# A change to a kernel

A Trainium2 kernel in raw Bass. Each change is traced through the code before it is run; then its result is given, and at the end why.

## The inputs

From the reference program:

~~~python
D_MODEL = 1024
BATCH = 1
SEQ = 1024
DEPTH = 1
N_MEM = 256
EPS = 1e-6
NEG_INF = -1e30
Q_BLOCK = 128
MLA_HEADS = 8
MLA_NOPE = 64
MLA_ROPE = 32
MLA_V = 64
MLA_Q_RANK = 256
MLA_KV_RANK = 128
ROPE_THETA = 10000.0
NSA_HEADS = 8
NSA_KV_GROUPS = 2
NSA_HD = 64
CMP_LEN = 32
CMP_STRIDE = 16
CMP_HIDDEN = 128
SLC_LEN = 64
SLC_TOPK = 16
WIN = 512
FORCE_SCORE = 1e9
REL_BUCKETS = 32
REL_MAX_EXACT = 16
REL_MAX_DIST = 512
MEM_HEADS = 4
MEM_HD = 64
N_EXPERTS = 32
TOP_K = 4
D_FF = 1024
SWIGLU_LIMIT = 7.0
SWIGLU_ALPHA = 1.702
MOE_BLOCK = 128
D_MIX = MLA_HEADS * MLA_V + NSA_HEADS * NSA_HD
IN_SPLIT_SIZES = (MLA_Q_RANK, MLA_KV_RANK, MLA_ROPE, NSA_HEADS * NSA_HD) + (NSA_KV_GROUPS * NSA_HD,) * 6 + (3 * NSA_HEADS,)
IN_COLS = sum(IN_SPLIT_SIZES)
kernel_name = "hymba_mla_nsa_t5bias_memxattn_gptoss_moe"
~~~

The reference program's inputs, by name, type and shape:

~~~text
x: float32 [1, 1024, 1024]
mem: float32 [1, 256, 1024]
g_attn_norm: float32 [1, 1024]
w_in: float32 [1, 1024, 1720]
g_cq: float32 [1, 256]
w_uq: float32 [1, 256, 768]
g_ckv: float32 [1, 128]
w_ukv: float32 [1, 128, 1024]
g_q_mla: float32 [1, 96]
g_k_mla: float32 [1, 96]
cmp_k_pos: float32 [1, 32, 64]
cmp_k_w1: float32 [1, 32, 64, 128]
cmp_k_w2: float32 [1, 128, 64]
cmp_v_pos: float32 [1, 32, 64]
cmp_v_w1: float32 [1, 32, 64, 128]
cmp_v_w2: float32 [1, 128, 64]
g_q_nsa: float32 [1, 64]
g_k_nsa: float32 [1, 64]
rel_table: float32 [32, 8]
g_out_mla: float32 [1, 512]
g_out_nsa: float32 [1, 512]
w_out: float32 [1, 1024, 1024]
g_mem_norm: float32 [1, 1024]
g_mem_src: float32 [1, 1024]
w_mq: float32 [1, 1024, 256]
w_mkv: float32 [1, 1024, 512]
g_mq: float32 [1, 64]
g_mk: float32 [1, 64]
w_mo: float32 [1, 256, 1024]
g_moe_norm: float32 [1, 1024]
router_w: float32 [1, 1024, 32]
router_b: float32 [1, 32]
w_gate_up: float32 [1, 32, 1024, 2048]
b_gate_up: float32 [1, 32, 2048]
w_down: float32 [1, 32, 1024, 1024]
b_down: float32 [1, 32, 1024]
~~~

## The kernel

This version passes the check below. Parts that the changes do not touch are left out, as marked.

~~~python
from contextlib import ExitStack
import numpy as np
import concourse.bass as bass
from concourse import mybir
F32 = mybir.dt.float32
U32 = mybir.dt.uint32
I32 = mybir.dt.int32
ALU = mybir.AluOpType
ACT = mybir.ActivationFunctionType
AX = mybir.AxisListType
P = 128
D = 1024
S = 1024
NT = S // P
KD = D // P
EPS = 1e-6
NEG = -1e30
HM, NOPE, ROPE, VD = 8, 64, 32, 64
QK = NOPE + ROPE
QR, KVR = 256, 128
HN, G, HD = 8, 2, 64
HPG = HN // G
CMP_LEN, CMP_STRIDE, CMP_HID = 32, 16, 128
NCMP = (S - CMP_LEN) // CMP_STRIDE + 1
WIN = 512
BUCKETS, MAX_EXACT, MAX_DIST = 32, 16, 512
N_MEM, MH, MHD = 256, 4, 64
NE, TOPK, FF = 32, 4, 1024
LIMIT, ALPHA = 7.0, 1.702
IN_COLS = 1720
PCH = 430
C_CQ, C_CKV, C_KR, C_Q = 0, 256, 384, 416
C_KC, C_VC, C_KS, C_VS, C_KW, C_VW, C_GT = 928, 1056, 1184, 1312, 1440, 1568, 1696
REV = S + P
PASS = 256
# ... lines 36 to 38 left out
CREDIT = 8
def give_credit(eng, sems):
    for s in sems:
        eng.sem_inc(s, CREDIT)
class Chain:
    def __init__(self, eng, sem, turn=0, per=0):
        self.eng, self.sem, self.base, self.per, self.n = eng, sem, turn * per, per, 0
    def __call__(self, ins):
        ins.then_inc(self.sem, 1)
        self.n += 1
        self.eng.wait_ge(self.sem, CREDIT + self.base + self.n)
    def end(self):
        assert self.n == self.per, (self.n, self.per)
def bcast(ap, shape):
    return ap.to_broadcast(shape)
def hold(eng, sem):
    eng.sem_inc(sem)
class Env:
    pass
def add_tools(nc, e, ctx):
    e.sb = lambda n, s, d=F32: ctx.enter_context(nc.sbuf_tensor(n, s, d))
    e.sems, e.plain_sems = [], []
    def sem(name):
        e.sems.append(nc.alloc_semaphore(name=name))
        return e.sems[-1]
    def dma_sem(name):
        e.plain_sems.append(nc.alloc_semaphore(name=name))
        return e.plain_sems[-1]
    def clear_all():
        nc.clear_and_free_semaphores(e.sems + e.plain_sems)
# ... lines 69 to 71 left out
    e.sem = sem
    e.ps = ctx.enter_context(nc.psum_tensor("ps" + str(nc.next_id()), [P, 8, 512], F32))
    return e.sb, e.sem, e.ps
def stage_setup(nc, e):
    with ExitStack() as ctx:
        sb, sem, ps = add_tools(nc, e, ctx)
# ... lines 78 to 83 left out
        ident = sb("ident_s", [P, P])
        s_in, s_tab, s_rows, s_rowsum = sem("u_in"), sem("u_table"), sem("u_rows"), sem("u_row_done")
        s_out = sem("u_rev_stored")
        with nc.Block() as block:
            @block.gpsimd
            def _(pool):
                give_credit(pool, e.sems)
            @block.sync
            def _(sp):
# ... lines 93 to 95 left out
                sp.dma_start(ident[:, :], e.c_ident).then_inc(s_in, 16)
# ... lines 97 to 103 left out
            def _(dve):
                dve.memset(table[:, :], 0.0).then_inc(s_tab, 1)
                dve.wait_ge(s_in, CREDIT + 16 * 6)
                for k, neg in enumerate((negrow, negwin)):
                    dve.wait_ge(s_rows, CREDIT + k + 1)
                    dve.tensor_tensor(rev[:, k, :].rearrange("h (c n) -> h c n", c=3), ps[0:HN + 1, 0:3, 0:REV // 3],
                                      neg[:, :].rearrange("h (c n) -> h c n", c=3), ALU.add).then_inc(s_rowsum, 1)
# ... lines 111 to 114 left out
            def _(pe):
# ... lines 116 to 123 left out
                for half in range(2):
                    for j in range(8):
                        n = half * 8 + j
                        mm = pe.transpose(ps[:, 4 + n // 4, (n % 4) * NE:(n % 4 + 1) * NE],
                                          bgu[:, 2 * P * j + half:2 * P * (j + 1):2], ident[0:NE, 0:NE])
                mm.then_inc(s_rows, 1)
def stage_project(nc, e):
    with ExitStack() as ctx:
        sb, sem, ps = add_tools(nc, e, ctx)
        def pair(name, shape):
            return [sb(name + str(b), shape) for b in range(2)]
        w_in = sb("w_in", [P, KD, IN_COLS])
        w_uq = sb("w_uq", [P, 2, HM * QK])
        w_ukv = sb("w_ukv", [P, HM * (NOPE + VD)])
        ident = sb("ident_a", [P, P])
        g_x = sb("g_x", [P, KD])
        g_c = sb("g_c", [P, 3])
        g_qk = sb("g_qk", [P, 2 * HM, QK])
        g_qn = sb("g_qn", [P, HD])
        g_kn = sb("g_kn", [P, HD])
        inv_d = sb("inv_d", [P, 14])
        post = sb("post", [P, 14])
        post2 = sb("post2", [P, 16])
        eps = sb("eps_a", [P, 1])
        x = pair("x_a", [P, D])
        trig = pair("trig", [P, ROPE])
        sq = sb("sq_a", [P, IN_COLS])
        st = pair("st_a", [P, 4])
        xn = pair("xn_a", [P, D])
        hT = pair("hT_a", [P, KD, P])
        pr = pair("pr", [P, IN_COLS])
        st1 = pair("st1", [P, 14])
        cn = pair("cn", [P, 384])
        cT = pair("cT", [P, 3, P])
        qk = pair("qk", [P, 2 * HM, QK])
        sqk = sq[:, 0:2 * HM * QK].rearrange("p (h d) -> p h d", d=QK)
        st2 = pair("st2", [P, 16])
        ra = pair("ra", [P, 4, 2 * HM, 16])
        v_m = pair("v_m", [P, HM, VD])
        nq = pair("nq", [P, 768])
# ... lines 164 to 189 stand in the diff
                for dst, src in ((ident[:, :], e.c_ident), (w_in[:, :, :], e.w_in[0].rearrange("(k p) n -> p k n", p=P)),
                                 (w_uq[:, :, :], e.w_uq[0].rearrange("(k p) n -> p k n", p=P)), (w_ukv[:, :], e.w_ukv[0]),
                                 (inv_d[:, :], e.c_inv_d.partition_broadcast(P)), (post[:, :], e.c_post.partition_broadcast(P)),
                                 (post2[:, :], e.c_post2.partition_broadcast(P)),
                                 (g_qn[:, :], e.g_q_nsa[0].partition_broadcast(P)), (g_kn[:, :], e.g_k_nsa[0].partition_broadcast(P))):
                    sp.dma_start(dst, src).then_inc(s_w, 16)
                    n += 1
                for i in range(2 * HM):
                    sp.dma_start(g_qk[:, i, :], (e.g_q_mla if i < HM else e.g_k_mla)[0].partition_broadcast(P)).then_inc(s_w, 16)
                    n += 1
                with nc.allow_non_contiguous_dma("gain columns, once"):
                    for dst, src in ((g_x[:, :], e.g_attn_norm[0].rearrange("(k p) -> p k", p=P)),
                                     (g_c[:, 0:2], e.g_cq[0].rearrange("(k p) -> p k", p=P)),
                                     (g_c[:, 2:3], e.g_ckv[0].rearrange("(k p) -> p k", p=P))):
                        sp.dma_start(dst, src).then_inc(s_w, 16)
# ... lines 205 to 412 stand in the diff
        ident = sb("ident_c", [P, P])
        kcT = sb("kcT_all", [HD, 2, G, S])
        w1 = sb("w1", [HD, 2, CMP_LEN, CMP_HID])
        w2 = sb("w2", [CMP_HID, 2, HD])
        pos = sb("pos", [CMP_LEN, 2, HD])
        posT = sb("posT", [HD, 2, CMP_LEN])
        pb = sb("pb", [CMP_HID, 2])
        gk = sb("gk", [P, HD])
        eps = sb("eps_c", [P, 1])
        u = sb("u", [CMP_HID, 2, G * NCMP])
        hid = sb("hid", [CMP_HID, 2, G * NCMP])
        cc = sb("cc", [NCMP, 2 * G, HD])
        sq = sb("sq_c", [NCMP, G, HD])
        st = sb("st_c", [NCMP, G])
        kT = sb("kT_c", [HD, G, NCMP])
        s_in, s_ps, s_dv, s_act, s_out = (sem("c_" + n) for n in ("in", "pe", "dve", "act", "stored"))
        with nc.Block() as block:
            @block.gpsimd
            def _(pool):
                give_credit(pool, e.sems)
            @block.sync
            def _(sp):
                sp.dma_start(ident[:, :], e.c_ident).then_inc(s_in, 16)
                sp.dma_start(gk[:, :], e.g_k_nsa[0].partition_broadcast(P)).then_inc(s_in, 16)
                for i in range(2):
                    for g in range(G):
                        sp.dma_start(kcT[:, i, g, :], e.d_cn[i, g * HD:(g + 1) * HD, :]).then_inc(s_in, 16)
                for i, (a, b, c) in enumerate(((e.cmp_k_w1, e.cmp_k_w2, e.cmp_k_pos), (e.cmp_v_w1, e.cmp_v_w2, e.cmp_v_pos))):
                    sp.dma_start(w1[:, i, :, :], a[0].rearrange("l d f -> d l f")).then_inc(s_in, 16)
                    sp.dma_start(w2[:, i, :], b[0]).then_inc(s_in, 16)
                    sp.dma_start(pos[:, i, :], c[0]).then_inc(s_in, 16)
                sp.wait_ge(s_dv, CREDIT + 11)
                sp.dma_start(e.d_ck.rearrange("g d n -> d g n"), kT[:, :, :]).then_inc(s_out, 16)
                sp.dma_start(e.d_cv.rearrange("g n d -> n g d"), cc[:, G:, :]).then_inc(s_out, 16)
                sp.wait_ge(s_out, CREDIT + 32)
            @block.tensor
            def _(pe):
                pe.wait_ge(s_in, CREDIT + 16 * 12)
                for i in range(2):
                    mm = pe.transpose(ps[0:HD, 0, i * CMP_LEN:(i + 1) * CMP_LEN], pos[:, i, :], ident[0:CMP_LEN, 0:CMP_LEN])
# ... lines 453 to 467 left out
                for g in range(G):
                    mm = pe.transpose(ps[0:HD, 6, g * P:g * P + NCMP], cc[:, g, :], ident[0:NCMP, 0:NCMP])
                mm.then_inc(s_ps, 1)
            @block.scalar
            def _(act):
# ... lines 473 to 476 left out
                act.activation(st[:, :], st[:, :], ACT.Sqrt, bias=eps[0:NCMP, 0:1], scale=1.0 / HD).then_inc(s_act, 1)
            @block.vector
            def _(dve):
                n = [0]
                def step(ins):
                    ins.then_inc(s_dv, 1)
                    n[0] += 1
                    dve.wait_ge(s_dv, CREDIT + n[0])
                step(dve.memset(eps[:, :], EPS))
# ... lines 486 to 488 left out
                for i in range(2):
                    step(dve.tensor_copy(pb[:, i:i + 1], ps[:, 3 + i, 0:1]))
                    step(dve.tensor_scalar(u[:, i, :], ps[:, 1 + i, 0:G * NCMP], pb[:, i:i + 1], None, ALU.add))
# ... lines 492 to 494 left out
                step(dve.tensor_tensor(sq[:, :, :], cc[:, 0:G, :], cc[:, 0:G, :], ALU.mult))
                step(dve.tensor_reduce(st[:, :], sq[:, :, :], AX.X, ALU.add))
                dve.wait_ge(s_act, CREDIT + 3)
                dve.reciprocal(st[:, :], st[:, :]).then_inc(s_act, 1)
                dve.wait_ge(s_act, CREDIT + 4)
                dve.tensor_tensor(cc[:, 0:G, :], cc[:, 0:G, :], bcast(st[:, :].unsqueeze(2), [NCMP, G, HD]), ALU.mult).then_inc(s_act, 1)
                dve.wait_ge(s_act, CREDIT + 5)
                step(dve.tensor_tensor(cc[:, 0:G, :], cc[:, 0:G, :], bcast(gk[0:NCMP, :].unsqueeze(1), [NCMP, G, HD]), ALU.mult))
                dve.wait_ge(s_ps, CREDIT + 4)
                step(dve.tensor_copy(kT[:, :, :], ps[0:HD, 6, 0:G * P].rearrange("p (g n) -> p g n", g=G)[:, :, 0:NCMP]))
def stage_attend(nc, e):
# ... lines 506 to 520 left out
    with ExitStack() as ctx:
        sb, sem, ps = add_tools(nc, e, ctx)
        plain = e.dma_sem
        ident = sb("ident_t", [P, P])
# ... lines 525 to 531 left out
        gates = sb("gates", [P, NT, HN, 3])
# ... lines 533 to 541 left out
        s_s, s_m, s_p, s_o, s_y, s_dch = (plain("t_" + n) for n in ("scores", "max", "probs", "out", "y", "dve_chain"))
        s_oT, s_back = plain("t_out_copied"), plain("t_out_rows")
# ... lines 544 to 562 left out
        with nc.Block() as block:
# ... lines 564 to 567 left out
            def _(sp):
                def load_mla(hp):
# ... lines 570 to 572 left out
                    sp.dma_start(qm[:, k, :, :], e.d_qm[2 * hp:2 * hp + 2].rearrange("h d n -> d h n")).then_inc(s_lm[k], 16)
                    sp.dma_start(km[:, k, :, :], e.d_km[2 * hp:2 * hp + 2].rearrange("h d n -> d h n")).then_inc(s_lm[k], 16)
                    for h in range(2):
                        sp.dma_start(vm[:, k, h, :, :], e.d_vm[2 * hp + h].rearrange("(t p) d -> p t d", p=P)).then_inc(s_lm[k], 16)
                def load_nsa(hp):
                    k, g = hp % 2, hp // 2
                    sp.dma_start(qn[:, k, :], e.d_qn_flat[2 * hp:2 * hp + 2].rearrange("h d n -> (h d) n")).then_inc(s_ln[k], 16)
                    for h in range(2):
                        half = slice(h * HD, (h + 1) * HD)
                        sp.dma_start(kn[half, k, :, :], e.d_kn[:, g * HD:(g + 1) * HD, :].rearrange("w d n -> d w n")).then_inc(s_ln[k], 16)
                        sp.dma_start(ck[half, k, :], e.d_ck[g]).then_inc(s_ln[k], 16)
                        sp.dma_start(strip[:, k, h, :], e.bias_rows(0, 2 * hp + h, 0, S)).then_inc(s_ln[k], 16)
                        sp.dma_start(wstrip[:, k, h, :], e.bias_rows(1, 2 * hp + h, S - WIN - P, WIN + P)).then_inc(s_ln[k], 16)
                        sp.dma_start(vn[:, k, h, :, :], e.d_vn[h][g].rearrange("(t p) d -> p t d", p=P)).then_inc(s_ln[k], 16)
# ... lines 587 to 614 left out
            def _(pe):
                def scores(u):
# ... lines 617 to 623 left out
                    for piece, c0, w in pieces(u):
                        if piece >= 2:
                            pe.wait_ge(s_m, 2 * (piece - 1))
                        for h in range(2):
                            half = slice(h * HD, (h + 1) * HD)
                            out = ps[:, 2 * (piece % 2) + h, 0:w]
                            cols = slice(lo + c0, lo + c0 + w)
                            rows = slice(q * P, (q + 1) * P)
# ... lines 632 to 694 left out
            def _(act):
                def copies(u, g):
                    for h in range(2):
                        if by_scalar(h, g) and g < TURNS[u + 1] - TURNS[u]:
                            dst, src = copy_probs(act, u, h, g)
                            act.activation(dst, src, ACT.Copy).then_inc(s_cp[h], 1)
                def exps(u):
                    k, n = u % DEPTH, parts(u)
                    w = width(*UNITS[u][1:])
                    for h in range(2):
                        act.wait_ge(s_m, 2 * (FIRST[u + 1] - 1) + h + 1)
                        act.activation(sc[:, k, h, 0:w], sc[:, k, h, 0:w], ACT.Exp, bias=nm[:, k, h, n - 1:n], scale=-1.0,
                                       accum_out=rs[:, k, h:h + 1]).then_inc(s_p, 1)
# ... lines 708 to 722 left out
            def _(dve):
# ... lines 724 to 744 left out
                def copies(u, g):
                    for h in range(2):
                        if not by_scalar(h, g) and g < TURNS[u + 1] - TURNS[u]:
                            dst, src = copy_probs(dve, u, h, g)
# ... lines 749 to 752 left out
                def finish(u):
                    hp, b, q = UNITS[u]
                    k = u % DEPTH
                    stored, y = (s_ym, ym) if b == "m" else (s_yn, yn)
# ... lines 757 to 787 left out
def stage_memory(nc, e):
    with ExitStack() as ctx:
        sb, sem, ps = add_tools(nc, e, ctx)
        MT = N_MEM // P
        ident = sb("ident_m", [P, P])
        w = sb("w_mkv", [P, KD, 2 * MH * MHD])
        gx, gk = sb("gx_m", [P, KD]), sb("gk_m", [P, MHD])
        eps = sb("eps_m", [P, 1])
        m, mn, sq = sb("m", [P, MT, D]), sb("mn", [P, D]), sb("sq_m", [P, D])
        st, sk = sb("st_m", [P, 2]), sb("sk_m", [P, MH])
# ... lines 798 to 873 left out
def stage_mix(nc, e):
    with ExitStack() as ctx:
        sb, sem, ps = add_tools(nc, e, ctx)
        NX = NT
        ident, before, ones = sb("ident_x", [P, P]), sb("before", [P, P]), sb("ones", [P, P])
# ... lines 879 to 883 left out
        eps = sb("eps_x", [P, 1])
# ... lines 885 to 891 left out
        pr, pT = sb("pr_x", [P, MH, N_MEM]), sb("pT_x", [P, 2 * MH, P])
# ... lines 893 to 899 left out
        s_y, s_x = [sem(f"x_y{i}") for i in range(2)], [sem(f"x_x{i}") for i in range(NX)]
# ... lines 901 to 1064 left out
                        dve.tensor_tensor(halves(x[:, a % NX, :]), ps[:, 2:4, :], halves(x[:, a % NX, :]), ALU.add).then_inc(m["x1"], 1)
# ... lines 1066 to 1094 left out
                        dve.tensor_tensor(halves(x[:, c % NX, :]), ps[:, 0:2, :], halves(x[:, c % NX, :]), ALU.add).then_inc(m["x2"], 1)
# ... lines 1096 to 1209 left out
        sb, sem, ps = add_tools(nc, e, ctx)
# ... lines 1211 to 1259 left out
def stage_experts(nc, e):
    with ExitStack() as ctx:
        sb, sem, ps = add_tools(nc, e, ctx)
        NCH = 4
        JD = FF // P
        ident = sb("ident_e", [P, P])
        wg = sb("wg", [P, NCH, KD, 512])
        wd = e.w_rows[:, :, :].rearrange("p (c k) n -> p c k n", k=2)
        src, dst = sb("src", [P, 2, 2], U32), sb("dst", [P, 2, 2], U32)
        xg, xT = sb("xg", [P, 2, D]), sb("xT_e", [P, KD, PASS])
        bias = sb("bias", [P, 16])
# ... lines 1271 to 1273 left out
        s_id, s_src, s_dst, s_xT, s_xTc, s_xset = (sem("e_" + n) for n in
            ("ident", "source_rows", "target_rows", "rowsT", "rowsT_copied", "rows_set"))
        s_x, s_st = e.dma_sem("e_rows"), e.dma_sem("e_stored")
        s_wg = [sem(f"e_wg{c}") for c in range(NCH)]
        s_wd = [sem(f"e_wd{c}") for c in range(NCH)]
        s_gu, s_g, s_up, s_sig, s_a, s_down, s_y, s_sd, s_dch = (sem("e_" + n) for n in
            ("gate_up", "gate", "up", "sigmoid", "act", "down", "y", "scatter_done", "dve_chain"))
# ... lines 1281 to 1509 left out
        e.d_qm, e.d_km, e.d_vm = d("d_qm", [HM, QK, S]), d("d_km", [HM, QK, S]), d("d_vm", [HM, S, VD])
        e.d_qn_flat = d("d_qn", [HN, HD, S])
        e.d_qn = [e.d_qn_flat[p::2] for p in range(2)]
        e.d_kn, e.d_cn = d("d_kn", [2, G * HD, S]), d("d_cn", [2, G * HD, S])
        e.d_vn = [d("d_vs", [G, S, HD]), d("d_vw", [G, S, HD])]
        e.d_gt = d("d_gt", [S, HN * 3])
# ... lines 1516 to 1540 left out
    half = ROPE // 2
# ... lines 1542 to 1570 left out
    e.x, e.mem, e.g_attn_norm, e.w_in, e.g_cq, e.w_uq = (dram[n] for n in 'x mem g_attn_norm w_in g_cq w_uq'.split())
    e.g_ckv, e.w_ukv, e.g_q_mla, e.g_k_mla, e.cmp_k_pos, e.cmp_k_w1 = (dram[n] for n in 'g_ckv w_ukv g_q_mla g_k_mla cmp_k_pos cmp_k_w1'.split())
# ... lines 1573 to 1577 left out
    e.c_ones, e.c_trig, e.c_inv_d, e.c_post, e.c_post2, e.c_cvalid = (dram[n] for n in 'c_ones c_trig c_inv_d c_post c_post2 c_cvalid'.split())
# ... lines 1579 to 1583 left out
~~~

## The check

Each version is built for the chip and then run in the instruction-level simulator with its race detector on. The run must end, and the outputs must be finite and agree with the reference within bounds. A version can fail by a data race, a semaphore race, a deadlock, NaN or inf, wrong values, a read of memory that it has not written, or a refusal by the build. The simulator fills memory that was never written with NaN and refuses most reads of bytes that still belong to an earlier tile.

## Change 1, to the kernel above

~~~diff
--- before.py
+++ after.py
@@ -164,26 +164,26 @@
         gt = pair("gt", [P, 24])
         qkT = pair("qkT", [QK, 2 * HM, P])
         nT = pair("nT", [P, 8, P])
-        s_w, s_ssq, s_std, s_xn, s_xT, s_hT = (sem("a_" + n) for n in ("weights", "ssq", "std", "xn", "xT", "hT"))
-        s_pr, s_prA, s_prD, s_st1, s_std1, s_cn, s_cT, s_cTd = (sem("a_" + n) for n in ("proj", "projA", "projD", "st1", "std1", "cn", "cT", "cTd"))
-        s_up, s_upA, s_upD, s_st2, s_std2, s_nq, s_qk, s_gt = (sem("a_" + n) for n in ("up", "upA", "upD", "st2", "std2", "nq", "qk", "gates"))
-        s_oT, s_oTA, s_oTD, s_st, s_dch, s_ach = (sem("a_" + n) for n in ("outT", "outTA", "outTD", "stored", "dve_chain", "act_chain"))
-        s_qkg, s_ra, s_ro, s_eps = sem("a_qkg"), sem("a_ra"), sem("a_ro"), sem("a_eps")
+        s_w = e.dma_sem("a_weights")
+        names = lambda *ns: (e.dma_sem("a_" + n) for n in ns)
+        s_eps, s_ssq, s_std, s_xn, s_xT, s_hT = names("eps", "ssq", "std", "xn", "xT", "hT")
+        s_pr, s_prA, s_prD, s_st1, s_std1, s_cn, s_cT, s_cTd = names("proj", "projA", "projD", "st1", "std1", "cn", "cT", "cTd")
+        s_up, s_upA, s_upD, s_st2, s_std2, s_nq, s_gt = names("up", "upA", "upD", "st2", "std2", "nq", "gates")
+        s_n, s_q, s_nT, s_qA, s_qD, s_qkg, s_ra, s_ro, s_qk = names("turned_n", "turned_q", "nT", "qkTA", "qkTD", "qkg", "ra", "ro", "qk")
+        s_dch = e.dma_sem("a_dve_chain")
+        s_st = [e.dma_sem(f"a_stored{b}") for b in range(2)]
         s_x, s_trig = e.dma_sem("a_x"), e.dma_sem("a_trig")
-        DVE_A = 17
         with nc.Block() as block:
             @block.gpsimd
             def _(pool):
-                give_credit(pool, e.sems)
-                with pool.Fori(0, NT // 2) as u:
-                    pool.wait_ge(s_xn, CREDIT + 2 * u)
-                    hold(pool, e.pool_passed)
-                    for b in range(2):
-                        pool.dma_start(x[b][:, :], e.x[0, bass.ds((2 * u + b) * P, P), :]).then_inc(s_x, 16)
-                    pool.wait_ge(s_qk, CREDIT + 2 * u)
-                    hold(pool, e.pool_passed)
-                    for b in range(2):
-                        pool.dma_start(trig[b][:, :], e.c_trig[bass.ds((2 * u + b) * P, P), :]).then_inc(s_trig, 16)
+                for t in range(0, NT):
+                    b, rows = t % 2, slice(t * P, (t + 1) * P)
+                    if t >= 2:
+                        pool.wait_ge(s_xn, t - 1)
+                    pool.dma_start(x[b][:, :], e.x[0, rows, :]).then_inc(s_x, 16)
+                    if t >= 2:
+                        pool.wait_ge(s_qk, t - 1)
+                    pool.dma_start(trig[b][:, :], e.c_trig[rows, :]).then_inc(s_trig, 16)
             @block.sync
             def _(sp):
                 n = 0
@@ -205,208 +205,230 @@
                         n += 1
                 assert n == 28
                 sp.dma_start(e.d_bias.rearrange("h p n -> p h n"), bass.AP(e.d_rev.tensor, 0, [[0, P], [REV, 2 * (HN + 1)], [1, REV]])).then_inc(e.rev_copied, 16)
-                with sp.Fori(0, NT // 2) as u:
-                    for b in range(2):
-                        t = 2 * u + b
-                        rows = bass.ds(t * P, P)
-                        sp.wait_ge(s_upD, CREDIT + t + 1)
-                        sp.dma_start(e.d_vm[:, rows, :].rearrange("h p d -> p h d"), v_m[b][:, :, :]).then_inc(s_st, 16)
-                        sp.wait_ge(s_gt, CREDIT + t + 1)
-                        sp.dma_start(e.d_gt[rows, :], gt[b][:, :]).then_inc(s_st, 16)
-                        for i, c in enumerate((C_VS, C_VW)):
-                            sp.dma_start(e.d_vn[i][:, rows, :].rearrange("g p d -> p g d"),
-                                         pr[b][:, c:c + 128].rearrange("p (g d) -> p g d", d=HD)).then_inc(s_st, 16)
-                    for b in range(2):
-                        t = 2 * u + b
-                        rows = bass.ds(t * P, P)
-                        sp.wait_ge(s_oTA, CREDIT + t + 1)
-                        sp.wait_ge(s_oTD, CREDIT + t + 1)
-                        hold(sp, e.sp_passed)
-                        sp.dma_start(e.d_qm[:, :, rows].rearrange("h d p -> d h p"), qkT[b][:, 0:HM, :]).then_inc(s_st, 16)
-                        sp.dma_start(e.d_km[:, :, rows].rearrange("h d p -> d h p"), qkT[b][:, HM:, :]).then_inc(s_st, 16)
-                        for par in range(2):
-                            sp.dma_start(e.d_qn[par][:, :, rows].rearrange("j d p -> d j p"), nT[b][HD * par:HD * (par + 1), 0:4, :]).then_inc(s_st, 16)
-                        sp.dma_start(e.d_kn[:, :, rows].rearrange("w d p -> d w p"), nT[b][:, 4:6, :]).then_inc(s_st, 16)
-                        sp.dma_start(e.d_cn[:, :, rows].rearrange("w d p -> d w p"), nT[b][:, 6:8, :]).then_inc(s_st, 16)
-                sp.wait_ge(s_st, CREDIT + 160 * NT)
+                for t in range(NT):
+                    b, rows = t % 2, slice(t * P, (t + 1) * P)
+                    sp.wait_ge(s_prA, t + 1)
+                    sp.wait_ge(s_prD, t + 1)
+                    for i, c in enumerate((C_VS, C_VW)):
+                        sp.dma_start(e.d_vn[i][:, rows, :].rearrange("g p d -> p g d"),
+                                     pr[b][:, c:c + 128].rearrange("p (g d) -> p g d", d=HD)).then_inc(s_st[b], 16)
+                    sp.wait_ge(s_upD, t + 1)
+                    sp.dma_start(e.d_vm[:, rows, :].rearrange("h p d -> p h d"), v_m[b][:, :, :]).then_inc(s_st[b], 16)
+                    sp.wait_ge(s_gt, t + 1)
+                    sp.dma_start(e.d_gt[rows, :], gt[b][:, :]).then_inc(s_st[b], 16)
+                    sp.wait_ge(s_nT, t + 1)
+                    for par in range(2):
+                        sp.dma_start(e.d_qn[par][:, :, rows].rearrange("j d p -> d j p"), nT[b][HD * par:HD * (par + 1), 0:4, :]).then_inc(s_st[b], 16)
+                    sp.dma_start(e.d_kn[:, :, rows].rearrange("w d p -> d w p"), nT[b][:, 4:6, :]).then_inc(s_st[b], 16)
+                    sp.dma_start(e.d_cn[:, :, rows].rearrange("w d p -> d w p"), nT[b][:, 6:8, :]).then_inc(s_st[b], 16)
+                    sp.wait_ge(s_qA, t + 1)
+                    sp.wait_ge(s_qD, t + 1)
+                    sp.dma_start(e.d_qm[:, :, rows].rearrange("h d p -> d h p"), qkT[b][:, 0:HM, :]).then_inc(s_st[b], 16)
+                    sp.dma_start(e.d_km[:, :, rows].rearrange("h d p -> d h p"), qkT[b][:, HM:, :]).then_inc(s_st[b], 16)
+                for b in range(2):
+                    sp.wait_ge(s_st[b], 160 * (NT // 2))
             @block.scalar
             def _(act):
-                act.wait_ge(s_w, CREDIT + 16 * 28)
-                act.wait_ge(s_eps, CREDIT + 1)
-                with act.Fori(0, NT // 2) as u:
-                    ch = Chain(act, s_ach, u, 2)
-                    act.wait_ge(s_x, 32 * u + 32)
-                    hold(act, e.act_passed)
-                    for b in range(2):
-                        t = 2 * u + b
-                        act.wait_ge(s_std1, CREDIT + t - 1)
-                        act.activation(xn[b][:, :], x[b][:, :], ACT.Square, accum_out=st[b][:, 0:1]).then_inc(s_ssq, 1)
-                        act.wait_ge(s_ssq, CREDIT + t + 1)
-                        act.activation(st[b][:, 1:2], st[b][:, 0:1], ACT.Sqrt, bias=eps[:, 0:1], scale=1.0 / D).then_inc(s_std, 1)
-                    for b in range(2):
-                        t = 2 * u + b
-                        act.wait_ge(s_pr, CREDIT + t + 1)
-                        act.wait_ge(s_st, CREDIT + 320 * u)
-                        act.activation(pr[b][:, 0:2 * PCH].rearrange("p (c n) -> p c n", c=2), ps[:, 4 * b:4 * b + 2, 0:PCH], ACT.Copy).then_inc(s_prA, 1)
-                    for b in range(2):
-                        t = 2 * u + b
-                        act.wait_ge(s_st1, CREDIT + t + 1)
-                        act.activation(st1[b][:, :], st1[b][:, :], ACT.Sqrt, bias=eps[:, 0:1]).then_inc(s_std1, 1)
-                    for b in range(2):
-                        t = 2 * u + b
-                        act.wait_ge(s_up, CREDIT + t + 1)
-                        act.activation(qk[b][:, 0:HM, :].rearrange("p (c n) d -> p c (n d)", c=2), ps[:, 4 * b:4 * b + 2, 0:4 * QK], ACT.Copy).then_inc(s_upA, 1)
-                        act.wait_ge(s_prD, CREDIT + t + 1)
-                        ch(act.activation(gt[b][:, :], pr[b][:, C_GT:C_GT + 24], ACT.Sigmoid))
-                    for b in range(2):
-                        t = 2 * u + b
-                        act.wait_ge(s_st2, CREDIT + t + 1)
-                        act.activation(st2[b][:, :], st2[b][:, :], ACT.Sqrt, bias=eps[:, 0:1], scale=1.0 / QK).then_inc(s_std2, 1)
-                    for b in range(2):
-                        t = 2 * u + b
-                        act.wait_ge(s_oT, CREDIT + 4 * u + 1 + b)
-                        act.activation(nT[b][:, :, :].rearrange("p (c n) d -> p c (n d)", c=2), ps[:, 4 * b:4 * b + 2, :], ACT.Copy).then_inc(s_gt, 1)
-                    for b in range(2):
-                        t = 2 * u + b
-                        act.wait_ge(s_oT, CREDIT + 4 * u + 3 + b)
-                        act.activation(qkT[b][:, 0:HM, :].rearrange("p (c n) d -> p c (n d)", c=2), ps[0:QK, 4 * b:4 * b + 2, :], ACT.Copy).then_inc(s_oTA, 1)
-                    ch.end()
+                def spread(t):
+                    b = t % 2
+                    act.wait_ge(s_x, 16 * t + 16)
+                    if t >= 2:
+                        act.wait_ge(s_xT, t - 1)
+                    act.activation(xn[b][:, :], x[b][:, :], ACT.Square, accum_out=st[b][:, 0:1]).then_inc(s_ssq, 1)
+                    act.wait_ge(s_ssq, t + 1)
+                    act.activation(st[b][:, 1:2], st[b][:, 0:1], ACT.Sqrt, bias=eps[:, 0:1], scale=1.0 / D).then_inc(s_std, 1)
+                def rest(t):
+                    b = t % 2
+                    act.wait_ge(s_st1, t + 1)
+                    act.activation(st1[b][:, :], st1[b][:, :], ACT.Sqrt, bias=eps[:, 0:1]).then_inc(s_std1, 1)
+                    act.wait_ge(s_up, t + 1)
+                    act.activation(qk[b][:, 0:HM, :].rearrange("p (c n) d -> p c (n d)", c=2), ps[:, 4 * b:4 * b + 2, 0:4 * QK], ACT.Copy).then_inc(s_upA, 1)
+                    act.wait_ge(s_st2, t + 1)
+                    act.activation(st2[b][:, :], st2[b][:, :], ACT.Sqrt, bias=eps[:, 0:1], scale=1.0 / QK).then_inc(s_std2, 1)
+                    act.wait_ge(s_prD, t + 1)
+                    act.activation(gt[b][:, :], pr[b][:, C_GT:C_GT + 24], ACT.Sigmoid).then_inc(s_gt, 1)
+                    act.wait_ge(s_n, t + 1)
+                    act.activation(nT[b][:, :, :].rearrange("p (c n) d -> p c (n d)", c=2), ps[:, 4 * b:4 * b + 2, :], ACT.Copy).then_inc(s_nT, 1)
+                    act.wait_ge(s_q, t + 1)
+                    act.activation(qkT[b][:, 0:HM, :].rearrange("p (c n) d -> p c (n d)", c=2), ps[0:QK, 4 * b:4 * b + 2, :], ACT.Copy).then_inc(s_qA, 1)
+                act.wait_ge(s_w, 16 * 28)
+                act.wait_ge(s_eps, 1)
+                spread(0)
+                spread(1)
+                for t in range(NT):
+                    b = t % 2
+                    act.wait_ge(s_pr, t + 1)
+                    if t >= 2:
+                        act.wait_ge(s_st[b], 160 * (t // 2))
+                    act.activation(pr[b][:, 0:2 * PCH].rearrange("p (c n) -> p c n", c=2), ps[:, 4 * b:4 * b + 2, 0:PCH], ACT.Copy).then_inc(s_prA, 1)
+                    if t + 2 < NT:
+                        spread(t + 2)
+                    rest(t)
             @block.vector
             def _(dve):
+                n = [0]
+                def ch(ins):
+                    ins.then_inc(s_dch, 1)
+                    n[0] += 1
+                    dve.wait_ge(s_dch, n[0])
+                def rows_of(t):
+                    b = t % 2
+                    dve.wait_ge(s_std, t + 1)
+                    ch(dve.reciprocal(st[b][:, 2:3], st[b][:, 1:2]))
+                    dve.tensor_scalar(xn[b][:, :], x[b][:, :], st[b][:, 2:3], None, ALU.mult).then_inc(s_xn, 1)
+                def columns_of(t):
+                    b = t % 2
+                    for c in range(2):
+                        dve.wait_ge(s_xT, t + 1)
+                        dve.tensor_tensor(hT[b][:, 4 * c:4 * c + 4, :], ps[:, 4 * b + c, :].rearrange("p (n d) -> p n d", d=P),
+                                          bcast(g_x[:, 4 * c:4 * c + 4].unsqueeze(2), [P, 4, P]), ALU.mult).then_inc(s_hT, 1)
+                def spreads(t):
+                    b = t % 2
+                    dve.wait_ge(s_pr, t + 1)
+                    if t >= 2:
+                        dve.wait_ge(s_st[b], 160 * (t // 2))
+                    dve.tensor_copy(pr[b][:, 2 * PCH:].rearrange("p (c n) -> p c n", c=2), ps[:, 4 * b + 2:4 * b + 4, 0:PCH]).then_inc(s_prD, 1)
+                    dve.wait_ge(s_prD, t + 1)
+                    dve.wait_ge(s_prA, t + 1)
+                    ch(dve.tensor_tensor(sq[:, :], pr[b][:, :], pr[b][:, :], ALU.mult))
+                    ch(dve.tensor_reduce(st1[b][:, 0:1], sq[:, C_CQ:C_CQ + QR], AX.X, ALU.add))
+                    ch(dve.tensor_reduce(st1[b][:, 1:2], sq[:, C_CKV:C_CKV + KVR], AX.X, ALU.add))
+                    ch(dve.tensor_reduce(st1[b][:, 2:10], sq[:, C_Q:C_Q + 512].rearrange("p (h d) -> p h d", d=HD), AX.X, ALU.add))
+                    ch(dve.tensor_reduce(st1[b][:, 10:12], sq[:, C_KS:C_KS + 128].rearrange("p (h d) -> p h d", d=HD), AX.X, ALU.add))
+                    ch(dve.tensor_reduce(st1[b][:, 12:14], sq[:, C_KW:C_KW + 128].rearrange("p (h d) -> p h d", d=HD), AX.X, ALU.add))
+                    dve.tensor_tensor(st1[b][:, :], st1[b][:, :], inv_d[:, :], ALU.mult).then_inc(s_st1, 1)
+                def rest(t):
+                    b = t % 2
+                    dve.wait_ge(s_std1, t + 1)
+                    ch(dve.reciprocal(st1[b][:, :], st1[b][:, :]))
+                    ch(dve.tensor_tensor(st1[b][:, :], st1[b][:, :], post[:, :], ALU.mult))
+                    ch(dve.tensor_scalar(cn[b][:, 0:QR], pr[b][:, C_CQ:C_CQ + QR], st1[b][:, 0:1], None, ALU.mult))
+                    dve.tensor_scalar(cn[b][:, QR:], pr[b][:, C_CKV:C_CKV + KVR], st1[b][:, 1:2], None, ALU.mult).then_inc(s_cn, 1)
+                    dve.wait_ge(s_cT, t + 1)
+                    dve.tensor_tensor(cT[b][:, :, :], ps[:, 4 * b + 3, 0:384].rearrange("p (n d) -> p n d", d=P),
+                                      bcast(g_c[:, :].unsqueeze(2), [P, 3, P]), ALU.mult).then_inc(s_cTd, 1)
+                    for dst, src, r, m in ((0, C_Q, 2, 8), (512, C_KS, 10, 2), (640, C_KW, 12, 2)):
+                        d3 = nq[b][:, dst:dst + m * HD].rearrange("p (h d) -> p h d", d=HD)
+                        dve.tensor_tensor(d3, pr[b][:, src:src + m * HD].rearrange("p (h d) -> p h d", d=HD),
+                                          bcast(st1[b][:, r:r + m].unsqueeze(2), [P, m, HD]), ALU.mult).then_inc(s_nq, 1)
+                    dve.wait_ge(s_nq, 4 * t + 3)
+                    ch(dve.tensor_tensor(nq[b][:, 0:512].rearrange("p (h d) -> p h d", d=HD), nq[b][:, 0:512].rearrange("p (h d) -> p h d", d=HD),
+                                         bcast(g_qn[:, :].unsqueeze(1), [P, 8, HD]), ALU.mult))
+                    dve.tensor_tensor(nq[b][:, 512:].rearrange("p (h d) -> p h d", d=HD), nq[b][:, 512:].rearrange("p (h d) -> p h d", d=HD),
+                                      bcast(g_kn[:, :].unsqueeze(1), [P, 4, HD]), ALU.mult).then_inc(s_nq, 1)
+                    dve.wait_ge(s_up, t + 1)
+                    kv = ps[:, 4 * b + 2:4 * b + 4, :].rearrange("p c (n d) -> p c n d", d=NOPE + VD)
+                    ch(dve.tensor_copy(qk[b][:, HM:, 0:NOPE].rearrange("p (c n) d -> p c n d", c=2), kv[:, :, :, 0:NOPE]))
+                    dve.tensor_copy(v_m[b][:, :, :].rearrange("p (c n) d -> p c n d", c=2), kv[:, :, :, NOPE:]).then_inc(s_upD, 1)
+                    ch(dve.tensor_copy(qk[b][:, HM:, NOPE:], bcast(pr[b][:, C_KR:C_KR + ROPE].unsqueeze(1), [P, HM, ROPE])))
+                    dve.wait_ge(s_upA, t + 1)
+                    ch(dve.tensor_tensor(sqk, qk[b][:, :, :], qk[b][:, :, :], ALU.mult))
+                    dve.tensor_reduce(st2[b][:, :], sqk, AX.X, ALU.add).then_inc(s_st2, 1)
+                    dve.wait_ge(s_std2, t + 1)
+                    ch(dve.reciprocal(st2[b][:, :], st2[b][:, :]))
+                    ch(dve.tensor_tensor(st2[b][:, :], st2[b][:, :], post2[:, :], ALU.mult))
+                    ch(dve.tensor_tensor(qk[b][:, :, :], qk[b][:, :, :], bcast(st2[b][:, :].unsqueeze(2), [P, 16, QK]), ALU.mult))
+                    dve.tensor_tensor(qk[b][:, :, :], qk[b][:, :, :], g_qk[:, :, :], ALU.mult).then_inc(s_qkg, 1)
+                    dve.wait_ge(s_qkg, t + 1)
+                    dve.wait_ge(s_trig, 16 * t + 16)
+                    x1, x2 = qk[b][:, :, NOPE:NOPE + 16], qk[b][:, :, NOPE + 16:]
+                    cos, sin = (bcast(trig[b][:, a:a + 16].unsqueeze(1), [P, 16, 16]) for a in (0, 16))
+                    for m, (half, factor) in enumerate(((x1, cos), (x2, sin), (x2, cos), (x1, sin))):
+                        dve.tensor_tensor(ra[b][:, m, :, :], half, factor, ALU.mult).then_inc(s_ra, 1)
+                    dve.wait_ge(s_ra, 4 * t + 4)
+                    dve.tensor_tensor(x1, ra[b][:, 0, :, :], ra[b][:, 1, :, :], ALU.subtract).then_inc(s_ro, 1)
+                    dve.tensor_tensor(x2, ra[b][:, 2, :, :], ra[b][:, 3, :, :], ALU.add).then_inc(s_qk, 1)
+                    dve.wait_ge(s_q, t + 1)
+                    dve.tensor_copy(qkT[b][:, HM:, :].rearrange("p (c n) d -> p c (n d)", c=2), ps[0:QK, 4 * b + 2:4 * b + 4, :]).then_inc(s_qD, 1)
                 dve.memset(eps[:, :], EPS).then_inc(s_eps, 1)
-                dve.wait_ge(s_w, CREDIT + 16 * 28)
-                with dve.Fori(0, NT // 2) as u:
-                    ch = Chain(dve, s_dch, u, 2 * DVE_A)
-                    for b in range(2):
-                        t = 2 * u + b
-                        dve.wait_ge(s_std, CREDIT + t + 1)
-                        ch(dve.reciprocal(st[b][:, 2:3], st[b][:, 1:2]))
-                        dve.tensor_scalar(xn[b][:, :], x[b][:, :], st[b][:, 2:3], None, ALU.mult).then_inc(s_xn, 1)
-                    for b in range(2):
-                        t = 2 * u + b
-                        dve.wait_ge(s_xT, CREDIT + t + 1)
-                        dve.wait_ge(s_pr, CREDIT + t - 1)
-                        dve.tensor_tensor(hT[b][:, :, :].rearrange("p (c n) d -> p c n d", c=2), ps[:, 4 * b:4 * b + 2, :].rearrange("p c (n d) -> p c n d", d=P),
-                                          bcast(g_x[:, :].rearrange("p (c n) -> p c n", c=2).unsqueeze(3), [P, 2, 4, P]), ALU.mult).then_inc(s_hT, 1)
-                    for b in range(2):
-                        t = 2 * u + b
-                        dve.wait_ge(s_pr, CREDIT + t + 1)
-                        dve.wait_ge(s_st, CREDIT + 320 * u)
-                        dve.tensor_copy(pr[b][:, 2 * PCH:].rearrange("p (c n) -> p c n", c=2), ps[:, 4 * b + 2:4 * b + 4, 0:PCH]).then_inc(s_prD, 1)
-                        dve.wait_ge(s_prD, CREDIT + t + 1)
-                        dve.wait_ge(s_prA, CREDIT + t + 1)
-                        ch(dve.tensor_tensor(sq[:, :], pr[b][:, :], pr[b][:, :], ALU.mult))
-                        ch(dve.tensor_reduce(st1[b][:, 0:1], sq[:, C_CQ:C_CQ + QR], AX.X, ALU.add))
-                        ch(dve.tensor_reduce(st1[b][:, 1:2], sq[:, C_CKV:C_CKV + KVR], AX.X, ALU.add))
-                        ch(dve.tensor_reduce(st1[b][:, 2:10], sq[:, C_Q:C_Q + 512].rearrange("p (h d) -> p h d", d=HD), AX.X, ALU.add))
-                        ch(dve.tensor_reduce(st1[b][:, 10:12], sq[:, C_KS:C_KS + 128].rearrange("p (h d) -> p h d", d=HD), AX.X, ALU.add))
-                        ch(dve.tensor_reduce(st1[b][:, 12:14], sq[:, C_KW:C_KW + 128].rearrange("p (h d) -> p h d", d=HD), AX.X, ALU.add))
-                        dve.tensor_tensor(st1[b][:, :], st1[b][:, :], inv_d[:, :], ALU.mult).then_inc(s_st1, 1)
-                    for b in range(2):
-                        t = 2 * u + b
-                        dve.wait_ge(s_std1, CREDIT + t + 1)
-                        ch(dve.reciprocal(st1[b][:, :], st1[b][:, :]))
-                        ch(dve.tensor_tensor(st1[b][:, :], st1[b][:, :], post[:, :], ALU.mult))
-                        ch(dve.tensor_scalar(cn[b][:, 0:QR], pr[b][:, C_CQ:C_CQ + QR], st1[b][:, 0:1], None, ALU.mult))
-                        dve.tensor_scalar(cn[b][:, QR:], pr[b][:, C_CKV:C_CKV + KVR], st1[b][:, 1:2], None, ALU.mult).then_inc(s_cn, 1)
-                    for b in range(2):
-                        t = 2 * u + b
-                        dve.wait_ge(s_cT, CREDIT + t + 1)
-                        dve.tensor_tensor(cT[b][:, :, :], ps[:, 4 * b + 3, 0:384].rearrange("p (n d) -> p n d", d=P),
-                                          bcast(g_c[:, :].unsqueeze(2), [P, 3, P]), ALU.mult).then_inc(s_cTd, 1)
-                        for dst, src, r, n in ((0, C_Q, 2, 8), (512, C_KS, 10, 2), (640, C_KW, 12, 2)):
-                            d3 = nq[b][:, dst:dst + n * HD].rearrange("p (h d) -> p h d", d=HD)
-                            dve.tensor_tensor(d3, pr[b][:, src:src + n * HD].rearrange("p (h d) -> p h d", d=HD),
-                                              bcast(st1[b][:, r:r + n].unsqueeze(2), [P, n, HD]), ALU.mult).then_inc(s_nq, 1)
-                        dve.wait_ge(s_nq, CREDIT + 4 * t + 3)
-                        ch(dve.tensor_tensor(nq[b][:, 0:512].rearrange("p (h d) -> p h d", d=HD), nq[b][:, 0:512].rearrange("p (h d) -> p h d", d=HD),
-                                             bcast(g_qn[:, :].unsqueeze(1), [P, 8, HD]), ALU.mult))
-                        dve.tensor_tensor(nq[b][:, 512:].rearrange("p (h d) -> p h d", d=HD), nq[b][:, 512:].rearrange("p (h d) -> p h d", d=HD),
-                                          bcast(g_kn[:, :].unsqueeze(1), [P, 4, HD]), ALU.mult).then_inc(s_nq, 1)
-                    for b in range(2):
-                        t = 2 * u + b
-                        dve.wait_ge(s_up, CREDIT + t + 1)
-                        kv = ps[:, 4 * b + 2:4 * b + 4, :].rearrange("p c (n d) -> p c n d", d=NOPE + VD)
-                        ch(dve.tensor_copy(qk[b][:, HM:, 0:NOPE].rearrange("p (c n) d -> p c n d", c=2), kv[:, :, :, 0:NOPE]))
-                        dve.tensor_copy(v_m[b][:, :, :].rearrange("p (c n) d -> p c n d", c=2), kv[:, :, :, NOPE:]).then_inc(s_upD, 1)
-                        ch(dve.tensor_copy(qk[b][:, HM:, NOPE:], bcast(pr[b][:, C_KR:C_KR + ROPE].unsqueeze(1), [P, HM, ROPE])))
-                        dve.wait_ge(s_upA, CREDIT + t + 1)
-                        ch(dve.tensor_tensor(sqk, qk[b][:, :, :], qk[b][:, :, :], ALU.mult))
-                        dve.tensor_reduce(st2[b][:, :], sqk, AX.X, ALU.add).then_inc(s_st2, 1)
-                    for b in range(2):
-                        t = 2 * u + b
-                        dve.wait_ge(s_std2, CREDIT + t + 1)
-                        ch(dve.reciprocal(st2[b][:, :], st2[b][:, :]))
-                        ch(dve.tensor_tensor(st2[b][:, :], st2[b][:, :], post2[:, :], ALU.mult))
-                        ch(dve.tensor_tensor(qk[b][:, :, :], qk[b][:, :, :], bcast(st2[b][:, :].unsqueeze(2), [P, 16, QK]), ALU.mult))
-                        dve.tensor_tensor(qk[b][:, :, :], qk[b][:, :, :], g_qk[:, :, :], ALU.mult).then_inc(s_qkg, 1)
-                        dve.wait_ge(s_qkg, CREDIT + t + 1)
-                        dve.wait_ge(s_trig, 32 * u + 32)
-                        hold(dve, e.dve_passed)
-                        x1, x2 = qk[b][:, :, NOPE:NOPE + 16], qk[b][:, :, NOPE + 16:]
-                        cos, sin = (bcast(trig[b][:, a:a + 16].unsqueeze(1), [P, 16, 16]) for a in (0, 16))
-                        for n, (half, factor) in enumerate(((x1, cos), (x2, sin), (x2, cos), (x1, sin))):
-                            dve.tensor_tensor(ra[b][:, n, :, :], half, factor, ALU.mult).then_inc(s_ra, 1)
-                        dve.wait_ge(s_ra, CREDIT + 4 * t + 4)
-                        dve.tensor_tensor(x1, ra[b][:, 0, :, :], ra[b][:, 1, :, :], ALU.subtract).then_inc(s_ro, 1)
-                        dve.tensor_tensor(x2, ra[b][:, 2, :, :], ra[b][:, 3, :, :], ALU.add).then_inc(s_qk, 1)
-                    for b in range(2):
-                        t = 2 * u + b
-                        dve.wait_ge(s_oT, CREDIT + 4 * u + 3 + b)
-                        dve.tensor_copy(qkT[b][:, HM:, :].rearrange("p (c n) d -> p c (n d)", c=2), ps[0:QK, 4 * b + 2:4 * b + 4, :]).then_inc(s_oTD, 1)
-                        dve.wait_ge(s_oTD, CREDIT + t + 1)
-                    ch.end()
+                dve.wait_ge(s_w, 16 * 28)
+                rows_of(0)
+                rows_of(1)
+                columns_of(0)
+                for t in range(NT):
+                    if t + 1 < NT:
+                        columns_of(t + 1)
+                    spreads(t)
+                    if t + 2 < NT:
+                        rows_of(t + 2)
+                    rest(t)
             @block.tensor
             def _(pe):
-                pe.wait_ge(s_w, CREDIT + 16 * 28)
-                with pe.Fori(0, NT // 2) as u:
-                    for b in range(2):
-                        t = 2 * u + b
-                        pe.wait_ge(s_xn, CREDIT + t + 1)
-                        pe.wait_ge(s_oTA, CREDIT + t - 1)
-                        pe.wait_ge(s_oTD, CREDIT + t - 1)
-                        for k in range(KD):
-                            mm = pe.transpose(ps[:, 4 * b + k // 4, (k % 4) * P:(k % 4 + 1) * P], xn[b][:, k * P:(k + 1) * P], ident[:, :])
-                        mm.then_inc(s_xT, 1)
-                    for b in range(2):
-                        t = 2 * u + b
-                        pe.wait_ge(s_hT, CREDIT + t + 1)
-                        for c in range(4):
-                            for k in range(KD):
-                                mm = pe.matmul(ps[:, 4 * b + c, 0:PCH], hT[b][:, k, :], w_in[:, k, c * PCH:(c + 1) * PCH], start=(k == 0), stop=(k == KD - 1))
+                def turn_x(t):
+                    b = t % 2
+                    pe.wait_ge(s_xn, t + 1)
+                    if t >= 2:
+                        pe.wait_ge(s_qA, t - 1)
+                        pe.wait_ge(s_qD, t - 1)
+                    for k in range(KD):
+                        mm = pe.transpose(ps[:, 4 * b + k // 4, (k % 4) * P:(k % 4 + 1) * P], xn[b][:, k * P:(k + 1) * P], ident[:, :])
+                    mm.then_inc(s_xT, 1)
+                def into(t, c, ks):
+                    b = t % 2
+                    for k in ks:
+                        if c == 0 and k % 4 == 0:
+                            pe.wait_ge(s_hT, 2 * t + k // 4 + 1)
+                        mm = pe.matmul(ps[:, 4 * b + c, 0:PCH], hT[b][:, k, :], w_in[:, k, c * PCH:(c + 1) * PCH], start=(k == 0), stop=(k == KD - 1))
+                    if c == 3 and ks[-1] == KD - 1:
                         mm.then_inc(s_pr, 1)
-                    for b in range(2):
-                        t = 2 * u + b
-                        pe.wait_ge(s_cn, CREDIT + t + 1)
-                        pe.wait_ge(s_prD, CREDIT + t + 1)
-                        for k in range(3):
-                            mm = pe.transpose(ps[:, 4 * b + 3, k * P:(k + 1) * P], cn[b][:, k * P:(k + 1) * P], ident[:, :])
-                        mm.then_inc(s_cT, 1)
-                    for b in range(2):
-                        t = 2 * u + b
-                        pe.wait_ge(s_cTd, CREDIT + t + 1)
-                        pe.wait_ge(s_prA, CREDIT + t + 1)
-                        for c in range(2):
-                            for k in range(2):
-                                pe.matmul(ps[:, 4 * b + c, 0:4 * QK], cT[b][:, k, :], w_uq[:, k, c * 4 * QK:(c + 1) * 4 * QK], start=(k == 0), stop=(k == 1))
-                        for c in range(2):
-                            mm = pe.matmul(ps[:, 4 * b + 2 + c, :], cT[b][:, 2, :], w_ukv[:, c * 512:(c + 1) * 512], start=True, stop=True)
-                        mm.then_inc(s_up, 1)
-                    for b in range(2):
-                        t = 2 * u + b
-                        pe.wait_ge(s_nq, CREDIT + 4 * t + 4)
-                        pe.wait_ge(s_upA, CREDIT + t + 1)
-                        for j in range(8):
-                            src = nq[b][:, j * P:(j + 1) * P] if j < 6 else pr[b][:, C_KC + (j - 6) * P:C_KC + (j - 5) * P]
-                            mm = pe.transpose(ps[:, 4 * b + j // 4, (j % 4) * P:(j % 4 + 1) * P], src, ident[:, :])
-                        mm.then_inc(s_oT, 1)
-                    for b in range(2):
-                        t = 2 * u + b
-                        pe.wait_ge(s_qk, CREDIT + t + 1)
-                        pe.wait_ge(s_gt, CREDIT + t + 1)
-                        for j in range(2 * HM):
-                            mm = pe.transpose(ps[0:QK, 4 * b + j // 4, (j % 4) * P:(j % 4 + 1) * P], qk[b][:, j, :], ident[:, :])
-                        mm.then_inc(s_oT, 1)
+                def turn_c(t):
+                    b = t % 2
+                    pe.wait_ge(s_cn, t + 1)
+                    pe.wait_ge(s_prD, t + 1)
+                    for k in range(3):
+                        mm = pe.transpose(ps[:, 4 * b + 3, k * P:(k + 1) * P], cn[b][:, k * P:(k + 1) * P], ident[:, :])
+                    mm.then_inc(s_cT, 1)
+                def up(t):
+                    b = t % 2
+                    pe.wait_ge(s_cTd, t + 1)
+                    pe.wait_ge(s_prA, t + 1)
+                    for c in range(2):
+                        for k in range(2):
+                            pe.matmul(ps[:, 4 * b + c, 0:4 * QK], cT[b][:, k, :], w_uq[:, k, c * 4 * QK:(c + 1) * 4 * QK], start=(k == 0), stop=(k == 1))
+                    for c in range(2):
+                        mm = pe.matmul(ps[:, 4 * b + 2 + c, :], cT[b][:, 2, :], w_ukv[:, c * 512:(c + 1) * 512], start=True, stop=True)
+                    mm.then_inc(s_up, 1)
+                def turn_n(t):
+                    b = t % 2
+                    pe.wait_ge(s_nq, 4 * t + 4)
+                    pe.wait_ge(s_upA, t + 1)
+                    for j in range(8):
+                        src = nq[b][:, j * P:(j + 1) * P] if j < 6 else pr[b][:, C_KC + (j - 6) * P:C_KC + (j - 5) * P]
+                        mm = pe.transpose(ps[:, 4 * b + j // 4, (j % 4) * P:(j % 4 + 1) * P], src, ident[:, :])
+                    mm.then_inc(s_n, 1)
+                def turn_q(t):
+                    b = t % 2
+                    pe.wait_ge(s_qk, t + 1)
+                    pe.wait_ge(s_nT, t + 1)
+                    for j in range(2 * HM):
+                        mm = pe.transpose(ps[0:QK, 4 * b + j // 4, (j % 4) * P:(j % 4 + 1) * P], qk[b][:, j, :], ident[:, :])
+                    mm.then_inc(s_q, 1)
+                pe.wait_ge(s_w, 16 * 28)
+                turn_x(0)
+                for c in range(4):
+                    into(0, c, range(KD))
+                turn_x(1)
+                for t in range(NT):
+                    more = t + 1 < NT
+                    if more:
+                        into(t + 1, 0, range(KD))
+                        into(t + 1, 1, range(4))
+                    turn_c(t)
+                    if more:
+                        into(t + 1, 1, range(4, 6))
+                    up(t)
+                    if more:
+                        into(t + 1, 1, range(6, KD))
+                        into(t + 1, 2, range(4))
+                    turn_n(t)
+                    if more:
+                        into(t + 1, 2, range(4, KD))
+                        into(t + 1, 3, range(4))
+                    turn_q(t)
+                    if more:
+                        into(t + 1, 3, range(4, KD))
+                    if t + 2 < NT:
+                        turn_x(t + 2)
 def stage_compress(nc, e):
     with ExitStack() as ctx:
         sb, sem, ps = add_tools(nc, e, ctx)
~~~

### Trace

1. Hunks, in order.
- Hunk 1, declarations: stage_project's semaphores become plain (`e.dma_sem`, no credit). `s_oT` splits into `s_n` and `s_q`, `s_nT` is new, `s_oTA`/`s_oTD` become `s_qA`/`s_qD`, and `s_st` becomes two semaphores by parity.
- Hunk 1, pool: `Fori` over pairs becomes a Python loop over t = 0..7. The credit and the holds go.
- Hunk 2, sync: stores are per tile, with `s_st[b]`.
- Hunk 2, scalar: `spread`, `rest`, and the copy into `pr`.
- Hunk 2, vector: `rows_of`, `columns_of` (two halves, two `s_hT` increments), `spreads`, `rest`.
- Hunk 2, tensor: projection of tile t+1 is interleaved with the work of tile t. Tile t owns PSUM banks 4b..4b+3, b = t % 2.

2. Names and credit. Every wait in the new stage drops CREDIT, and every semaphore it names is made by `e.dma_sem`, which appends to `e.plain_sems`; `give_credit` touched only `e.sems`. The bases agree at zero. The left-out lines hide where the final `clear_all` is called. Loop variable `n` in the vector block is renamed `m`.

3. hT and its banks. Tile 0: `columns_of(0)` c=0 reads bank 0 and raises `s_hT` to 1; c=1 reads bank 1 and raises it to 2. PE k=0 waits 1 and writes bank 0; k=4 waits 2; bank 1 is written only after that. Tile 7 waits 15 and 16. The removed `dve.wait_ge(s_pr, t - 1)` guarded hT reuse. Tile 2's columns run in iteration t=1, after `spreads(0)` waited `s_pr` >= 1. In general `columns_of(t+1)` follows `spreads(t-1)`, which waited `s_pr` >= t, so tile t-1's matmuls are finished.

4. The other PSUM handovers. `turn_c` writes bank 4b+3 after `s_prD`. `up` writes all four banks after `s_cTd` and `s_prA`; bank 4b+2 was covered by `s_prD`. `turn_n` writes 4b and 4b+1 after `s_upA`. `turn_q` waits `s_nT` for those two, and `s_qk`, which follows the vector reads of 4b+2 and 4b+3. `turn_x(t+2)` waits `s_qA` and `s_qD` >= t+1, which also clears banks 4b+2 and 4b+3 for `into(t+2, 2..3)`. A bank holding a half-finished group of tile t+1 belongs to the other parity, so `start=True` in tile t's banks clears no bits of it.

5. xn, x and st. `spread(2)` waits `s_xT` >= 1, so xn[0] has been read by PE, which itself waited `s_xn`. Pool reloads x[0] for t=2 after `s_xn` >= 1; the scalar Square of tile 0 came earlier through `s_std`. These close.

6. Stores. Per tile: 2 of vn, 1 vm, 1 gt, 2 qn, 1 kn, 1 cn, 1 qm, 1 km = 10, giving 160. Tile 2 waits `s_st[0]` >= 160, tile 7 waits `s_st[1]` >= 480, and the end waits 640 each. Can tile t's own stores meet the wait for tile t-2? They need `s_prA` and `s_prD` >= t+1, each incremented behind its engine's own wait on `s_st[b]`. They cannot. That wait also protects pr, v_m, gt, nT and qkT: tile t-2's last stores follow `s_nT`, `s_qA` and `s_qD`.

7. Does the order deadlock? Start: `turn_x(0)`, `rows_of(0)`, `rows_of(1)`, `columns_of(0)`, `into(0, ...)`, `turn_x(1)`. At t=0 vector does `columns_of(1)` (needs `s_xT` 2), PE does `into(1,0)`, vector `spreads(0)` then `rows_of(2)`. That needs x2. Pool issues x2 after trig1 and `s_xn` >= 1, both available. At t=1, `rows_of(3)` needs x3; pool reaches it after trig2, which needs `s_qk` >= 1, incremented in `rest(0)`. At t=5, x7 sits behind trig6, needing `s_qk` >= 5 from `rest(4)`. At t=7 no further tile is requested. No cycle is seen.

8. Vector chains. `s_nq` gives 4 per tile and the wait is 4t+3. `s_ra` gives 4 and the wait is 4t+4. `sq` is reread as `sqk`; its last reduce raises `s_st2`, which precedes `s_std2`, so the next tile's write is ordered. cn and cT reuse lies behind the store wait of step 6. These close.

9. The load semaphores. Pool issues, for t=0 and t=1 with no wait at all, `pool.dma_start(x[b][:, :], ...).then_inc(s_x, 16)`. Both go to one `s_x`. Scalar waits `act.wait_ge(s_x, 16 * t + 16)`: 16 for tile 0. Is x0 the only transfer that can supply those 16? The Trainium skill's DMA page says a DMA raises its semaphore by +1 from each of up to 16 engines that finish independently, and that with two DMAs in flight on one semaphore the later one's early completions can fill the earlier one's count. With 15 parts of x0 and one of x1 landed, `s_x` is 16 while part of x[0] is unwritten. Sharing the pool queue does not order them.

10. Is there a hidden order? Between x0 and x1 pool issues only trig0, with no wait. The removed code waited `32 * u + 32`, the sum of both transfers, and issued the next pair only after the pair's predecessors were consumed; the new wait names a partial sum. Later tiles repeat this: x3 may be issued after `s_xn` >= 2 and `s_qk` >= 1, while the wait for x2 is ordered earlier through `s_xn` only for tiles already normalised. `s_xn` >= 2 says nothing of x2, so x2 and x3 can overlap too.

11. `s_trig` is shared by both buffers too. trig0 and trig1 are issued unguarded, and vector waits `16 * t + 16` = 16 for tile 0, though only in `rest(0)`, after `rows_of(2)` and so after scalar's wait for x2, which pool issues behind both.

12. The removed `hold` increments feed `e.*_passed` semaphores whose waits, if any, are in lines left out; nothing is concluded from them.

13. Weighing. PSUM, buffer reuse, store counts and order all close. What remains is step 9: the wait of 16 on `s_x` can be met by increments of either of two unordered loads, and step 11 has the same form. Met first is the scalar wait for tile 0. A detector that reports ambiguous waits should name a semaphore race before any value goes wrong. The doubt is whether it treats transfers of one pool queue as completing in order.

Verdict before the run: it fails with a semaphore race (chance of passing: 35 in 100).

### Result

The version failed with a semaphore race.

~~~text
SemaphoreRace: Activation (I-509) waits for semaphore $136 a_x >= 16, which can be met by Pool (I-307) (incremented it to 16) and also by Pool (I-309) (incremented it to 32): on hardware the wait may pass after either.
~~~

## Trying a fix

Step 9 found it: I-307 and I-309 are the unguarded loads of x0 and x1, taking `a_x` to 16 and 32, while I-509 is tile 0's wait for 16. A repair can separate transfers in flight: one semaphore per buffer, for `trig` too.

~~~diff
--- before.py
+++ after.py
@@ -173,5 +173,6 @@
         s_dch = e.dma_sem("a_dve_chain")
         s_st = [e.dma_sem(f"a_stored{b}") for b in range(2)]
-        s_x, s_trig = e.dma_sem("a_x"), e.dma_sem("a_trig")
+        s_x = [e.dma_sem(f"a_x{b}") for b in range(2)]
+        s_trig = [e.dma_sem(f"a_trig{b}") for b in range(2)]
         with nc.Block() as block:
             @block.gpsimd
@@ -181,8 +182,8 @@
                     if t >= 2:
                         pool.wait_ge(s_xn, t - 1)
-                    pool.dma_start(x[b][:, :], e.x[0, rows, :]).then_inc(s_x, 16)
+                    pool.dma_start(x[b][:, :], e.x[0, rows, :]).then_inc(s_x[b], 16)
                     if t >= 2:
                         pool.wait_ge(s_qk, t - 1)
-                    pool.dma_start(trig[b][:, :], e.c_trig[rows, :]).then_inc(s_trig, 16)
+                    pool.dma_start(trig[b][:, :], e.c_trig[rows, :]).then_inc(s_trig[b], 16)
             @block.sync
             def _(sp):
@@ -232,5 +233,5 @@
                 def spread(t):
                     b = t % 2
-                    act.wait_ge(s_x, 16 * t + 16)
+                    act.wait_ge(s_x[b], 16 * (t // 2) + 16)
                     if t >= 2:
                         act.wait_ge(s_xT, t - 1)
@@ -331,5 +332,5 @@
                     dve.tensor_tensor(qk[b][:, :, :], qk[b][:, :, :], g_qk[:, :, :], ALU.mult).then_inc(s_qkg, 1)
                     dve.wait_ge(s_qkg, t + 1)
-                    dve.wait_ge(s_trig, 16 * t + 16)
+                    dve.wait_ge(s_trig[b], 16 * (t // 2) + 16)
                     x1, x2 = qk[b][:, :, NOPE:NOPE + 16], qk[b][:, :, NOPE + 16:]
                     cos, sin = (bcast(trig[b][:, a:a + 16].unsqueeze(1), [P, 16, 16]) for a in (0, 16))
~~~

Each buffer's semaphore now has one load outstanding. Tile t+2's x load follows `s_xn` >= t+1, hence tile t's wait on `s_x[b]`; its trig load follows `s_qk` >= t+1, hence the wait on `s_trig[b]`. Counts run 16 to 64 over four tiles per parity. Two more semaphores are taken. The main risk is a fault that this one hid, perhaps around the dropped holds, whose waits, if any, are not printed. Chance of passing: 82 in 100.

The patched version passed the check.

The run confirms that one semaphore per buffer removes the race and that no other fault appears under the check; the patched version was not run on a chip. The patch cures the fault without a new wait: x0 and x1 may still be in flight together, and the per-tile form stays. The separate semaphores are not the only repair: holding each later load behind the wait for the earlier one would also remove the race. The `trig` half was not tested alone, and the risk forecast around the dropped holds did not show.

## Why change 1 failed

The rule that decides: a DMA's increment that a wait for another DMA did not count is safe, where the waiting engine does not already know the counted increments landed, only if it is ordered after that wait or after the increments that it counted, and x1's increments are ordered after neither. The Trainium skill's DMA page gives the reason on the chip: partial increments of two transfers can make up one count, so Scalar may square an x[0] that is only partly landed. Before the change, `32 * u + 32` was the full sum of the loads issued, and the next pair waited for `s_xn`.

The trace in hindsight. Step 9 decided it.

Step 10 is false where it says "x2 and x3 can overlap too". Pool issues x3 after trig2, which waits `s_qk` >= 1. That comes from `rest(0)`, which Vector runs after `rows_of(2)`, and `rows_of(2)` needs `s_std` >= 3, hence Scalar's wait for 48, the sum of x0, x1 and x2. The same chain keeps every later x(t) and x(t+1) apart, so "Later tiles repeat this" holds for tile 1 alone: x1 can overlap x2, since x2 needs only `s_xn` >= 1.

The message does not name `s_trig`, and the patched version removes the sharing.

The result settles step 13's doubt for this wait: the detector does not take the increments of x0 and x1, on one pool queue, as landing in order.

To carry over. When a wait for the sum of a pair of DMAs is split into one wait per transfer, check for each wait that every increment that it does not count is ordered after the wait or after the increments that it counts. Otherwise hold the later load back, or give each buffer its own semaphore and make the same check there.
